# A change to a kernel

A Trainium2 kernel in raw Bass. Each change is traced through the code before it is run; then its result is given, and at the end why.

## The inputs

From the reference program:

~~~python
D_MODEL = 1024
BATCH = 1
SEQ = 256
DEPTH = 2
N_MIXERS = 2
N_CONV = (DEPTH + 1) // 2
N_NSA = DEPTH // 2
CONV_WIDTH = 31
HEAD_DIM = 64
N_HEADS = D_MODEL // HEAD_DIM
N_KV = 4
GROUP = N_HEADS // N_KV
CMP_BLOCK = 32
CMP_STRIDE = 16
CMP_HIDDEN = 256
SLC_BLOCK = 64
N_SEL = 16
WINDOW = 512
Q_BLOCK = 32
ROPE_THETA = 10000.0
NSA_IN = N_HEADS * HEAD_DIM + 6 * N_KV * HEAD_DIM + 3 * N_HEADS
N_GROUPS = 4
EXPERTS_PER_GROUP = 8
N_EXPERTS = N_GROUPS * EXPERTS_PER_GROUP
EXPERT_TOPK = 2
D_EXPERT = 512
EXPERT_BLOCK = 256
PLE_DIM = 256
EPS = 1e-6
NEG = -1e30
kernel_name = "hybrid_conv_nsa_hmoe_ple"
_drawn_inputs = setup_inputs
def setup_inputs(seed: int = 0) -> dict:
    key = jax.random.key(seed)
    ks = iter(jax.random.split(key, 40))
    D, F = D_MODEL, D_EXPERT
    def nrm(shape, fan_in):
        return jax.random.normal(next(ks), shape, jnp.float32) * (fan_in ** -0.5)
    def gain(shape):
        return 1.0 + 0.02 * jax.random.normal(next(ks), shape, jnp.float32)
    def small(shape, s=0.02):
        return s * jax.random.normal(next(ks), shape, jnp.float32)
    x = jax.random.normal(next(ks), (BATCH, SEQ, D), jnp.float32)
    p = jax.random.normal(next(ks), (DEPTH, BATCH, SEQ, PLE_DIM), jnp.float32)
    offset = jax.random.randint(next(ks), (BATCH, 1), 0, 1024, dtype=jnp.int32)
    positions = (offset + jnp.arange(SEQ, dtype=jnp.int32)[None, :]).astype(jnp.int32)
    return {
        "x": x, "p": p, "positions": positions,
        "g_mix": gain((DEPTH, D)), "g_ffn": gain((DEPTH, D)), "g_ple": gain((DEPTH, D)),
        "conv_w_pw1": nrm((N_CONV, D, 2 * D), D), "conv_b_pw1": small((N_CONV, 2 * D)),
        "conv_w_dw": nrm((N_CONV, CONV_WIDTH, D), CONV_WIDTH), "conv_b_dw": small((N_CONV, D)),
        "conv_ln_g": gain((N_CONV, D)), "conv_ln_b": small((N_CONV, D)),
        "conv_w_pw2": nrm((N_CONV, D, D), D), "conv_b_pw2": small((N_CONV, D)),
        "nsa_w_in": nrm((N_NSA, D, NSA_IN), D),
        "nsa_q_norm": gain((N_NSA, HEAD_DIM)), "nsa_k_norm": gain((N_NSA, 3, HEAD_DIM)),
        "nsa_cmp_pe": small((N_NSA, 2, CMP_BLOCK, HEAD_DIM), 0.1),
        "nsa_cmp_w1": nrm((N_NSA, 2, CMP_BLOCK * HEAD_DIM, CMP_HIDDEN), CMP_BLOCK * HEAD_DIM),
        "nsa_cmp_w2": nrm((N_NSA, 2, CMP_HIDDEN, HEAD_DIM), CMP_HIDDEN),
        "nsa_w_out": nrm((N_NSA, N_HEADS * HEAD_DIM, D), N_HEADS * HEAD_DIM),
        "moe_w_rg": nrm((DEPTH, D, N_GROUPS), D), "moe_b_rg": small((DEPTH, N_GROUPS), 0.01),
        "moe_w_re": nrm((DEPTH, D, N_EXPERTS), D), "moe_b_re": small((DEPTH, N_EXPERTS), 0.01),
        "moe_w_gate": nrm((DEPTH, N_EXPERTS, D, F), D), "moe_w_up": nrm((DEPTH, N_EXPERTS, D, F), D),
        "moe_w_down": nrm((DEPTH, N_EXPERTS, F, D), F),
        "ple_w_proj": nrm((DEPTH, PLE_DIM, D), PLE_DIM), "ple_w_gate": nrm((DEPTH, D, D), D),
    }
def setup_inputs(seed=0):
    import zlib
    import numpy as np
    out = dict(_drawn_inputs(seed))
    spreads = {}
    factors = {'g_ple': 8.0, 'nsa_q_norm': 8.0, 'nsa_k_norm': 8.0, 'moe_b_rg': 2.769, 'moe_b_re': 4.107}
    for name, (base, spread) in spreads.items():
        noise = np.random.default_rng([zlib.crc32(name.encode()), seed]).standard_normal(out[name].shape)
        drawn = base * np.exp(spread * noise) if base else spread * noise
        out[name] = __import__('jax').numpy.asarray(drawn.astype(out[name].dtype))
    for name, factor in factors.items():
        out[name] = (out[name] * factor).astype(out[name].dtype)
    return out
~~~

## The kernel

This version passes the check below. Parts that the changes do not touch are left out, as marked.

~~~python
from contextlib import ExitStack
import numpy as np
import concourse.bass as bass
from concourse import mybir
ALU = mybir.AluOpType
# ... lines 6 to 11 stand in the diff
D = 1024
T = 256
NT = T // P
KD = D // P
TAPS = 31
# ... lines 17 to 19 left out
NG, NE, NEG_E = 4, 32, 8
# ... lines 21 to 24 left out
NEG = -1e30
# ... lines 26 to 29 left out
PW1_PARTS = ((0, 1), (1, 2), (2, 4), (4, 8))
# ... lines 31 to 39 stand in the diff
BGU, BGX, BHT, BY = 4, 5, 6, 7
HELD = NE // 2
FILLERS = 5
H_DVE = [0, 4, 6, 10, 14, 16, 20]
# ... lines 44 to 46 left out
ROW_MIX, ROW_FFN, ROW_PLE, ROW_BPW1, ROW_BDW, ROW_LNG, ROW_LNB, NROWS = 0, 16, 32, 48, 64, 72, 80, 88
def build(nc, x, p, positions, g_mix, g_ffn, g_ple, conv_w_pw1, conv_b_pw1, conv_w_dw, conv_b_dw,
# ... lines 49 to 51 left out
    with ExitStack() as ctx:
        def sb(name, shape, dt=F32):
            return ctx.enter_context(nc.sbuf_tensor(name, shape, dt))
        def sem(name):
            return ctx.enter_context(nc.semaphore(name))
        PS = ctx.enter_context(nc.psum_tensor("PS", [P, 8, 512], F32))
        ring = sb("ring", [P, 2, 12288])
        wb = sb("wb", [P, 3, 4096])
        h = sb("h", [P, NT, D])
        hn = sb("hn", [P, NT, D])
        xnT = sb("xnT", [P, KD, T])
        ppw = sb("ppw", [P, 4096])
        ident = sb("ident", [P, P])
        ones = sb("ones", [P, P])
        upper = sb("upper", [P, P])
        cmask = sb("cmask", [P, 2, P])
        vecT = sb("vecT", [P, NROWS])
# ... lines 69 to 72 left out
        iot = sb("iot", [P, 32])
# ... lines 74 to 79 left out
        nhalf = sb("nhalf", [P, 1])
        colp = sb("colp", [P, 1])
# ... lines 82 to 93 stand in the diff
        eqr = carve(512).rearrange("p (a t) -> p a t", a=2)
        wT = [carve(256) for _ in range(2)]
# ... lines 96 to 113 left out
        W4 = carve(4).rearrange("p (t a) -> p t a", t=2)
        rt_mem, rt_off = A[:, xfree[0]:xfree[1]], [0]
        def rt(n):
            rt_off[0] += n
            assert rt_off[0] <= xfree[1] - xfree[0]
            return rt_mem[:, rt_off[0] - n:rt_off[0]]
        dg = rt(8).rearrange("p (t e) -> p t e", t=2)
        eg = rt(8).rearrange("p (t e) -> p t e", t=2)
# ... lines 122 to 127 stand in the diff
        excmp = rt(8)[:, 0:7]
        sm = rt(32).rearrange("p (n t) -> p n t", t=2)
        off[0] = 0
# ... lines 131 to 159 left out
        off[0] = 0
        sgm = [carve(256) for _ in range(2)]
        prow = carve(512)
        lsum = prow.rearrange("p (a t) -> p a t", a=2)
        mu, var = sgm
# ... lines 165 to 181 stand in the diff
            return ring[:, s, 8192:12288].rearrange("p (f c d) -> p f c d", f=2, c=2)
        def dense(buf):
            return buf.rearrange("p (k n) -> p k n", k=KD)
        WB = [wb[:, i, :] for i in range(3)]
        R0 = [ring[:, 0, 4096 * i:4096 * (i + 1)] for i in range(3)]
        R1 = [ring[:, 1, 4096 * i:4096 * (i + 1)] for i in range(3)]
        HX = [xnT[:, :, :].rearrange("p k q -> p (k q)"), h[:, :, :].rearrange("p t d -> p (t d)")]
# ... lines 189 to 195 stand in the diff
        rotq = S[:, 3072:5120].rearrange("p (t n e) -> p t n e", t=2, n=16)
# ... lines 197 to 204 left out
        Pb = [x_.rearrange("p (i n) -> p i n", i=2) for x_ in (ppw[:, 0:1536], ppw[:, 1536:3072], Pb2)]
# ... lines 206 to 212 stand in the diff
        ple_in = [sem(f"ple_in{i}") for i in range(2)]
# ... lines 214 to 220 left out
        held_in, hu_ok, gu_half = sem("held_in"), sem("hu_ok"), sem("gu_half")
        dn_in = [sem(f"dn_in{i}") for i in range(2)]
        out_st = sem("out_st")
        c_pool, c_dve, c_act = sem("c_pool"), sem("c_dve"), sem("c_act")
        const_ok = sem("const_ok")
        vtr, vec_ok = sem("vtr"), sem("vec_ok")
        h_dve, h_act = sem("h_dve"), sem("h_act")
        ssq_ok, var_ok, rs_ok, hn_dve, hn_act, tr_ok = sem("ssq_ok"), sem("var_ok"), sem("rs_ok"), sem("hn_dve"), sem("hn_act"), sem("tr_ok")
        xt_dve, xt_act = sem("xt_dve"), sem("xt_act")
        pw1_mm, sig_ok, glu_ok, conv_ok, lnmm, ln_c, ln_sq, ln_r, silu_ok, out_mm = [
            sem(s) for s in ("pw1_mm", "sig_ok", "glu_ok", "conv_ok", "lnmm", "ln_c", "ln_sq",
                             "ln_r", "silu_ok", "out_mm")]
        ptr, pT_ok, pp_mm, pp_ok = sem("ptr"), sem("pT_ok"), sem("pp_mm"), sem("pp_ok")
        rt_mm, rt_d, rt_e, rt_c, rt_pf, rt_s, rt_row, row_dve, row_act, tab_ok = [
            sem(s) for s in ("rt_mm", "rt_d", "rt_e", "rt_c", "rt_pf", "rt_s", "rt_row", "row_dve",
                             "row_act", "tab_ok")]
# ... lines 237 to 242 left out
        XN = ("x_sel", "x_ga", "x_xg", "x_xt", "x_xgT", "x_gu", "x_sil", "x_h", "x_ht", "x_hT", "x_y", "x_ysb", "x_done", "x_wT")
        X = {n: sem(n) for n in XN}
# ... lines 245 to 261 left out
        def _(sp):
            def cols(w, n):
                return w.rearrange("(k p) n -> p k n", p=P)[:, :, 512 * n:512 * (n + 1)]
            def gate_up_load(L, e, to, g, done):
                sp.dma_start(to, (moe_w_gate, moe_w_up)[g][L, e].rearrange("(p k) f -> p (k f)", k=8)).then_inc(done, 16)
            def down_load(L, e, to, done):
                sp.dma_start(to, moe_w_down[L, e].rearrange("(p k) d -> p (k d)", k=4)).then_inc(done, 16)
            def expert(L, e, s, used=None, held=None):
                if used is not None:
                    sp.wait_ge(gu_mm, used)
                for g in range(2):
# ... lines 273 to 276 left out
                    elif held != g:
                        gate_up_load(L, e, ring[:, s, 4096 * g:4096 * (g + 1)], g, gu_in[s])
                if used is not None:
# ... lines 280 to 285 stand in the diff
                        expert(L, it * 2 + s, s, it * 2 + (s - 1 + NE * L), held[s])
                m = HELD // 2
# ... lines 288 to 298 stand in the diff
                with sp.Fori(1, m) as it:
# ... lines 300 to 309 left out
                    sp.dma_start(invb, inv_freq.broadcast_to([P, DH // 2])).then_inc(rot_in, 16)
# ... lines 311 to 320 stand in the diff
                    o = P * (c0 % 4)
                    sp.dma_start(dense(PW1[2 * (c0 // 4) + g])[:, :, o:o + P * (c1 - c0)], w).then_inc(pw1_in[i], 16)
            for n in range(2):
# ... lines 324 to 338 stand in the diff
# ... lines 339 to 384 left out
        def _(pe):
            def norm_T(a, t):
                after_moe, late_tile = a in (2, 5), a in (1, 4) and t == 1
                if not (after_moe or late_tile):
                    pe.wait_ge(hn_act if t else hn_dve, HN_AT[a])
                for k in range(KD):
                    if after_moe and k % 2 == 0:
                        pe.wait_ge(h_act if k % 4 else h_dve, (H_ACT if k % 4 else H_DVE)[a] - 1 + k // 4)
                    if late_tile and k % 4 == 0:
                        pe.wait_ge(h_dve, H_DVE[a] - 1 + k // 4)
                    i = pe.transpose(PS[:, 4 + 2 * t + k // 4, (k % 4) * P:(k % 4 + 1) * P],
                                     (h if after_moe or late_tile else hn)[:, t, k * P:(k + 1) * P], ident[:, :])
                    if k % 4 == 3:
                        i.then_inc(tr_ok, 1)
            def xnT_ready(a, k, t):
                pe.wait_ge(xt_dve if k < 4 else xt_act, 2 * a + t + 1)
            def tokens_out(w, bank, t, done, a=None, lhs=xnT, start=True):
# ... lines 402 to 406 left out
                i.then_inc(done, 1)
            def embeddings_T(L):
# ... lines 409 to 419 stand in the diff
# ... lines 420 to 424 left out
                for k in range(KD):
                    xnT_ready(a, k, t)
                    i = pe.matmul(o, xnT[:, k, t * P:(t + 1) * P], wr[:, L, k, :], start=(t == 1 and k == 0), stop=(k == KD - 1))
# ... lines 428 to 443 stand in the diff
                    pe.wait_ge(conv_ok, c - 1)
                pe.wait_ge(xst_act, c + 2)
                for m in range(RUNS):
                    for q in range(4):
                        i = pe.matmul(PS[32 * q:32 * q + 32, 4 + c % 2, 0:T], dgb[c % 2][:, q, m, :],
                                      xst[c % 2][:, q, STACK * m:STACK * m + T], start=(m == 0), stop=(m == RUNS - 1))
                i.then_inc(tap_mm, 1)
            def pivot_sum():
# ... lines 452 to 467 stand in the diff
                if c == 0:
                    tap_columns()
                if c == 3:
# ... lines 471 to 501 stand in the diff
                        i = pe.matmul(PS[:, 2 * n + t, :], xnT[:, k, t * P:(t + 1) * P], dense(PW2[n])[:, k, :],
                                      start=(k == 0), stop=(k == KD - 1))
                    i.then_inc(out_mm, 1)
            def gather(lhs, between=None):
                for t in range(NT):
                    if t == 1 and between is not None:
                        between()
                    rows = hn[:, t, :].rearrange("q (p j c) -> q j p c", j=4, c=2)
# ... lines 510 to 539 left out
            def scatter(w):
# ... lines 541 to 544 left out
# ... lines 545 to 559 stand in the diff
                for t in range(NT):
                    pe.matmul(PS[:, 6, 32 * t:32 * t + 32], ones[0:1, :], iote[0:1, :], start=True, stop=False)
# ... lines 562 to 570 left out
                def rows(v, bk):
# ... lines 572 to 576 left out
                def extra_rounds():
                    pe.wait_ge(rt_c, 2 * L + 2)
# ... lines 579 to 594 stand in the diff
# ... lines 595 to 816 left out
            for t in range(NT):
                for n in range(2):
# ... lines 819 to 821 left out
                    if (t, n) == (1, 1):
                        pe.wait_ge(pT_ok, 2)
# ... lines 824 to 827 left out
        def _(pool):
            g = nc.gpsimd
            own = [0]
            def link(i):
# ... lines 832 to 842 stand in the diff
            link(g.affine_select(out=cmask[:, 1, :], in_=cmask[:, 1, :], compare_op=ALU.is_ge, fill=NEG, base=0,
# ... lines 844 to 915 left out
            link(g.tensor_scalar(diot[:, :], iot[:, :], -1.0, float(NE), ALU.mult, ALU.add))
# ... lines 917 to 923 stand in the diff
                else:
                    pool.wait_ge(conv_ok, c + 1)
                pool.wait_ge(ln_acc, 2 * (c - 1))
                g.tensor_tensor(lsum[:, 0, :], cT[:, 0, :] if c == 1 else lsum[:, 0, :], cT[:, c, :], ALU.add).then_inc(ln_acc, 1)
                pool.wait_ge(ln_sq, c + 1)
                g.tensor_tensor(lsum[:, 1, :], sqb[0] if c == 1 else lsum[:, 1, :], sqb[c % 2], ALU.add).then_inc(ln_acc, 1)
            for c in range(KD):
# ... lines 931 to 933 left out
                g.tensor_tensor(dgb[c % 2], stk[:, :].unsqueeze(1).unsqueeze(1).broadcast_to(shape),
# ... lines 935 to 941 stand in the diff
# ... lines 942 to 945 left out
            pool.wait_ge(h_dve, H_DVE[3])
# ... lines 947 to 965 left out
        def _(act):
            own = [0]
            def link(i):
                own[0] += 1
                i.then_inc(c_act, 1)
# ... lines 971 to 977 stand in the diff
                        act.wait_ge(h_act, H_ACT[a])
                nc.scalar.activation(hn[:, 1, :], h[:, 1, :], ACT.Square, accum_out=rstd[:, 0, 1:2]).then_inc(ssq_ok, 1)
            def scale_half(a):
                act.wait_ge(rs_ok, RS_BEFORE[a] + 2)
                nc.scalar.activation(hn[:, 1, :], h[:, 1, :], ACT.Copy, scale=rstd[:, 1, 1:2]).then_inc(hn_act, 1)
            def xnT_copy(a, row, t):
                act.wait_ge(tr_ok, 4 * a + 2 * t + 2)
                for k in range(4, KD):
# ... lines 986 to 997 stand in the diff
# ... lines 998 to 1001 left out
            def position_loads():
                for t in range(NT):
                    fill2(posi[:, t:t + 1], positions[0:1, t * P:(t + 1) * P].rearrange("o q -> q o"))
# ... lines 1005 to 1054 stand in the diff
                    q = slice(t * P, (t + 1) * P)
                    nc.scalar.activation(xnT[:, c, q], cT[:, c, q], ACT.Silu, scale=vecT[:, ROW_LNG + c:ROW_LNG + c + 1],
                                         bias=vecT[:, ROW_LNB + c:ROW_LNB + c + 1]).then_inc(silu_ok, 1)
            router_loads(1)
# ... lines 1059 to 1084 stand in the diff
                for j in range(4):
# ... lines 1086 to 1209 left out
        def _(dve):
            v = nc.vector
            own = [0]
            def link(i):
                own[0] += 1
                i.then_inc(c_dve, 1)
                dve.wait_ge(c_dve, own[0])
            def bc(ap, dims):
                return ap.broadcast_to(dims)
            def square_sum(a):
                if a > 0 and H_ACT[a]:
                    dve.wait_ge(h_act, H_ACT[a])
                if a > 0:
                    dve.wait_ge(h_dve, H_DVE[a] - (2 if a in (1, 3, 4) else 0))
                link(v.tensor_tensor_reduce(hn[:, 0, :], h[:, 0, :], h[:, 0, :], 1.0, 0.0, ALU.mult, ALU.add, rstd[:, 0, 0:1]))
                mean_square(0)
            def mean_square(t):
                v.tensor_scalar(rstd[:, 1, t:t + 1], rstd[:, 0, t:t + 1], 1.0 / D, EPS, ALU.mult, ALU.add).then_inc(var_ok, 1)
            def scale_half(a):
                dve.wait_ge(rs_ok, RS_BEFORE[a] + 1)
                v.tensor_scalar(hn[:, 0, :], h[:, 0, :], rstd[:, 1, 0:1], None, ALU.mult).then_inc(hn_dve, 1)
            def xnT_copy(a, row, t):
# ... lines 1232 to 1253 stand in the diff
                v.scalar_tensor_tensor(out=cv0[:, c, TAPS - 1:], in0=PS[:, c % 4, 0:T],
                                       scalar=vecT[:, ROW_BPW1 + c:ROW_BPW1 + c + 1], in1=sgm[c % 2],
                                       op0=ALU.add, op1=ALU.mult).then_inc(glu_ok, 1)
            def taps_out(c):
# ... lines 1258 to 1269 stand in the diff
                    dve.wait_ge(conv_ok, 3)
                    v.tensor_tensor(cT[:, 2, :], cT[:, 2, :], npv, ALU.add).then_inc(ln_c, 1)
                if c == 3:
                    dve.wait_ge(conv_ok, 2)
                    dve.wait_ge(lnmm, 1)
                    link(v.tensor_scalar(npv, PS[:, 6, T:2 * T], -1.0 / P, None, ALU.mult))
                    for k in range(2):
                        v.tensor_tensor(cT[:, k, :], cT[:, k, :], npv, ALU.add).then_inc(ln_c, 1)
                for w in range(DVE_TAPS):
# ... lines 1279 to 1287 left out
                    i.then_inc(c_dve, 1)
# ... lines 1289 to 1308 stand in the diff
                if c == 1:
                    dve.wait_ge(root_ok, 1)
                    link(v.reciprocal(var[:, 0:P], var[:, 0:P]))
                if c >= 1:
                    for k in ((0, 1) if c == 1 else (c,)):
                        dve.wait_ge(ln_c, k + 4)
                        v.tensor_tensor(cT[:, k, 0:P], cT[:, k, 0:P], var[:, 0:P], ALU.mult).then_inc(ln_r, 1)
# ... lines 1316 to 1323 left out
            def first_of(vals, mx_, onehot, key, n):
                link(v.tensor_reduce(mx_, vals, AX.X, ALU.max))
                link(v.tensor_tensor(onehot, vals, bc(mx_.unsqueeze(2), [P, 2, n]), ALU.is_equal))
                link(v.tensor_tensor(onehot, onehot, bc(diot[:, 0:n].unsqueeze(1), [P, 2, n]), ALU.mult))
                link(v.tensor_reduce(key, onehot, AX.X, ALU.max))
                link(v.tensor_tensor(onehot, onehot, bc(key.unsqueeze(2), [P, 2, n]), ALU.is_equal))
# ... lines 1330 to 1338 left out
# ... lines 1339 to 1345 stand in the diff
                    dve.wait_ge(hb_ok, 2)
# ... lines 1347 to 1365 left out
                for t in range(NT):
                    grp = [P, NG, NEG_E]
# ... lines 1368 to 1384 stand in the diff
                    v.tensor_tensor(dd2[:, k], pf, O12[:, k], ALU.mult).then_inc(c_dve, 1)
# ... lines 1386 to 1392 stand in the diff
                        own[0] += 1
                    dve.wait_ge(c_dve, own[0])
# ... lines 1395 to 1398 left out
                    if b == 0:
# ... lines 1400 to 1405 stand in the diff
                if L == 0:
                    v.tensor_copy(xtot[0:1, :], PS[0:1, 4, 351:352]).then_inc(c_dve, 1)
                    own[0] += 1
                    v.tensor_copy(tab[0:1, 1, :], PS[0:1, 4, 320:352])
                    dve.wait_ge(c_dve, own[0])
# ... lines 1411 to 1709 left out
~~~

## The check

Each version is built for the chip and then run in the instruction-level simulator with its race detector on. The run must end, and the outputs must be finite and agree with the reference within bounds. A version can fail by a data race, a semaphore race, a deadlock, NaN or inf, wrong values, a read of memory that it has not written, or a refusal by the build. The simulator fills memory that was never written with NaN and refuses most reads of bytes that still belong to an earlier tile.

## Change 1, to the kernel above

~~~diff
--- before.py
+++ after.py
@@ -6,6 +6,7 @@
 ACT = mybir.ActivationFunctionType
 F32 = mybir.dt.float32
 I32 = mybir.dt.int32
+U32 = mybir.dt.uint32
 AX = mybir.AxisListType
 P = 128
 DEPTH = 2
@@ -31,9 +32,8 @@
 PE_TAPS, STACK = 16, 4
 RUNS = PE_TAPS // STACK
 DVE_TAPS = TAPS - PE_TAPS
-GLU_AHEAD = KD - 1
 XW = T + STACK * (RUNS - 1)
-N_VEC, N_MISC, N_ROT, N_ATT = 7, 1 + 8 + 6, 5, 3
+N_VEC2, N_MISC, N_ROT, N_ATT = 6, 1 + 8 + 6, 5, 3
 SCALE = DH ** -0.5
 ROPE_THETA = 10000.0
 ACC = 0
@@ -82,12 +82,12 @@
         stk = sb("stk", [P, 32])
         xtot = sb("xtot", [P, 1])
         tab = sb("tab", [P, 2, NE], I32)
-        A = sb("arena", [P, 4400])
+        A = sb("arena", [P, 4384])
         off = [0]
         def carve(n):
             a = off[0]
             off[0] += n
-            assert off[0] <= 4400, off[0]
+            assert off[0] <= 4384, off[0]
             return A[:, a:a + n]
         srow = carve(512).rearrange("p (a t) -> p a t", a=2)
         wrow = carve(512).rearrange("p (a t) -> p a t", a=2)
@@ -122,6 +122,8 @@
         cg = rt(8).rearrange("p (t e) -> p t e", t=2)
         og = rt(8).rearrange("p (t e) -> p t e", t=2)
         lm = rt(64).rearrange("p (t e) -> p t e", t=2)
+        top = rt(16).rearrange("p (t n) -> p t n", t=2)
+        at2 = rt(4).rearrange("p (k t) -> p k t", k=2)
         dd2 = rt(128).rearrange("p (k t e) -> p k t e", k=2, t=2)
         O12 = rt(128).rearrange("p (k t e) -> p k t e", k=2, t=2)
         Cc = rt(64).rearrange("p (t e) -> p t e", t=2)
@@ -165,17 +167,18 @@
         wdw = carve(8 * TAPS).rearrange("p (c w) -> p c w", c=8)
         accb = carve(256)
         wst = carve(8 * 4 * RUNS).rearrange("p (q c m) -> p q c m", q=4, c=8)
-        xst = [x_.rearrange("p (q u) -> p q u", q=4) for x_ in (ppw[:, 2304:2304 + 4 * XW], carve(4 * XW))]
-        dgb = [x_.rearrange("p (q m s) -> p q m s", q=4, m=RUNS) for x_ in (ppw[:, 3392:3392 + 512], carve(512))]
+        xst = [x_.rearrange("p (q u) -> p q u", q=4) for x_ in (ppw[:, 2352:2352 + 4 * XW], carve(4 * XW))]
+        dgb = [x_.rearrange("p (q m s) -> p q m s", q=4, m=RUNS) for x_ in (ppw[:, 3440:3440 + 512], carve(512))]
         npv = carve(256)
         sqb = [carve(256) for _ in range(2)]
         bpw2 = wb[:, 1, 0:D]
         wdw_rows = ppw[0:TAPS, 3072:4096]
         posi = sb("posi", [P, 4], I32)
+        top_at = sb("top_at", [P, 2, 8], U32)
         pp = ppw[:, 0:2048].rearrange("p (t d) -> p t d", t=NT)
-        wproj = ppw[:, 2048:4096].rearrange("p (c d) -> p c d", c=2)
-        pin = ppw[:, 0:512].rearrange("p (t d) -> p t d", t=NT)
-        pT2 = eqr
+        wproj = [x_.rearrange("p (c d) -> p c d", c=2) for x_ in (wb[:, 1, 1536:3584], ppw[:, 2048:4096])]
+        pin = [x_.rearrange("p (t d) -> p t d", t=NT) for x_ in (wb[:, 1, 1024:1536], ppw[:, 0:512])]
+        pT2 = [wb[:, 1, 3584:4096].rearrange("p (c q) -> p c q", c=2), eqr]
         def w_gu(s):
             return ring[:, s, 0:8192].rearrange("p (g k f) -> p g k f", g=2, k=8)
         def w_dn(s):
@@ -189,7 +192,7 @@
         HU = ppw[:, 2048:4096]
         PW1 = [WB[0], WB[1], WB[2], R1[0]]
         PW2 = [R1[1], R1[2]]
-        cv0 = ppw[:, 0:KD * (T + TAPS - 1)].rearrange("p (k q) -> p k q", k=KD)
+        cv0 = ppw[:, 48:48 + KD * (T + TAPS - 1)].rearrange("p (k q) -> p k q", k=KD)
         cT = hn[:, :, :].rearrange("p t (k q) -> p (t k) q", q=T)
         S = ring[:, 1, :]
         raw = S[:, 0:3072].rearrange("p (t n e) -> p t n e", t=2, n=24)
@@ -206,7 +209,7 @@
         PcT = S[:, 6144:7168].rearrange("p (c q) -> p c q", c=4)
         qT = hn[:, :, :].rearrange("p t (k q) -> p (t k) q", q=T)
         kT = xnT[:, :, :].rearrange("p (s g) q -> p s g q", s=2)
-        x_in, vec_in, misc_in, emb_in = sem("x_in"), sem("vec_in"), sem("misc_in"), sem("emb_in")
+        x0_in, x_in, vec_in, vec2_in, misc_in, emb_in = sem("x0_in"), sem("x_in"), sem("vec_in"), sem("vec2_in"), sem("misc_in"), sem("emb_in")
         hb_ok, ln_acc = sem("hb_ok"), sem("ln_acc")
         pw1_in = [sem(f"pw1_in{i}") for i in range(4)]
         w2_in = [sem(f"w2_in{i}") for i in range(2)]
@@ -280,6 +283,8 @@
                     sp.wait_ge(y_mm, used)
                 if held != 2:
                     down_load(L, e, ring[:, s, 8192:12288], dn_in[s])
+            def up_rest(L):
+                return moe_w_up[L, HELD + 7].rearrange("(p k) f -> p (k f)", k=8)
             def experts(L):
                 def pair(it, held=(None, None)):
                     for s in range(2):
@@ -288,11 +293,14 @@
                 spare = moe_w_gate[L, HELD + 3].rearrange("(p k) f -> p (k f)", k=8)
                 sp.wait_ge(rt_mm, L + 1)
                 sp.dma_start(HX[0], spare[:, 0:2048]).then_inc(held_in, 16)
-                spare_up = moe_w_up[L, HELD + 7].rearrange("(p k) f -> p (k f)", k=8)
-                sp.wait_ge(pp_mm, 4 * (L + 1))
-                if L == 1:
+                spare_up = up_rest(L)
+                if L == 0:
+                    sp.wait_ge(pp_mm, 4)
+                    gate_up_load(0, HELD + 1, WB[1], 1, held_in)
+                else:
+                    sp.wait_ge(pp_mm, 8)
                     sp.wait_ge(gu_half, NE + 1)
-                sp.dma_start(HU, spare_up[:, 0:2048]).then_inc(held_in, 16)
+                    sp.dma_start(HU, spare_up[:, 0:2048]).then_inc(held_in, 16)
                 sp.wait_ge(hn_dve, HN_AT[3 * L + 1])
                 sp.wait_ge(acc_ok, 4 * (L + 1))
                 sp.dma_start(HX[1], spare[:, 2048:4096]).then_inc(held_in, 16)
@@ -311,10 +319,10 @@
                 for n in range(2):
                     sp.dma_start(dense(WB[n]), cols(ple_w_gate[L], n)).then_inc(ple_in[n], 16)
             def embeddings(L):
-                sp.dma_start(pin, p[L, 0].rearrange("(t q) d -> q t d", q=P)).then_inc(emb_in, 16)
-                sp.dma_start(wproj, ple_w_proj[L].rearrange("(c p) d -> p c d", p=P)).then_inc(emb_in, 16)
+                sp.dma_start(pin[L], p[L, 0].rearrange("(t q) d -> q t d", q=P)).then_inc(emb_in, 16)
+                sp.dma_start(wproj[L], ple_w_proj[L].rearrange("(c p) d -> p c d", p=P)).then_inc(emb_in, 16)
             for t in range(NT):
-                sp.dma_start(h[:, t, :], x[0, t * P:(t + 1) * P, :]).then_inc(x_in, 16)
+                sp.dma_start(h[:, t, :], x[0, t * P:(t + 1) * P, :]).then_inc((x0_in, x_in)[t], 16)
             for i, (c0, c1) in enumerate(PW1_PARTS):
                 for g in range(2):
                     w = conv_w_pw1[0].rearrange("(k p) n -> p k n", p=P)[:, :, D * g + P * c0:D * g + P * c1]
@@ -324,15 +332,14 @@
                 sp.dma_start(dense(PW2[n]), cols(conv_w_pw2[0], n)).then_inc(w2_in[n], 16)
             expert(0, 0, 0)
             sp.wait_ge(pw1_mm, 4)
+            embeddings(0)
             sp.dma_start(bpw2, conv_b_pw2.broadcast_to([P, D])).then_inc(x_in, 16)
             gate_up_load(0, HELD, WB[0], 0, held_in)
             sp.wait_ge(pw1_mm, 8)
             gate_up_load(0, 1, R1[0], 0, gu_in[1])
             down_load(0, HELD + 2, WB[2], held_in)
             sp.wait_ge(conv_ok, KD)
-            embeddings(0)
-            sp.wait_ge(hb_ok, 2)
-            gate_up_load(0, HELD + 1, WB[1], 1, held_in)
+            sp.dma_start(HU, up_rest(0)[:, 0:2048]).then_inc(held_in, 16)
             sp.wait_ge(out_mm, 3)
             gate_up_load(0, 1, R1[1], 1, gu_in[1])
             sp.wait_ge(out_mm, 4)
@@ -409,11 +416,11 @@
                 pe.wait_ge(emb_in, 32 * (L + 1))
                 for c in range(2):
                     for t in range(NT):
-                        i = pe.transpose(PS[:, 4, (2 * c + t) * P:(2 * c + t + 1) * P], pin[:, t, c * P:(c + 1) * P], ident[:, :])
+                        i = pe.transpose(PS[:, (7, 4)[L], (2 * c + t) * P:(2 * c + t + 1) * P], pin[L][:, t, c * P:(c + 1) * P], ident[:, :])
                 i.then_inc(ptr, 1)
             def embedding_product(L, n, t, c):
-                i = pe.matmul(PS[:, 2 * n + t, :], pT2[:, c, t * P:(t + 1) * P],
-                              wproj[:, c, 512 * n:512 * (n + 1)], start=(c == 0), stop=(c == 1))
+                i = pe.matmul(PS[:, 2 * n + t, :], pT2[L][:, c, t * P:(t + 1) * P],
+                              wproj[L][:, c, 512 * n:512 * (n + 1)], start=(c == 0), stop=(c == 1))
                 if c == 1:
                     i.then_inc(pp_mm, 1)
             def router_product(L, t):
@@ -428,16 +435,19 @@
                 if t == 1:
                     i.then_inc(rt_mm, 1)
             pe.wait_ge(const_ok, 1)
-            pe.wait_ge(vec_in, 16 * N_VEC)
-            pe.transpose(PS[:, 0, 0:NROWS], prow[0:NROWS, 0:P], ident[0:NROWS, 0:NROWS]).then_inc(vtr, 1)
-            norm_T(0, 0)
-            norm_T(0, 1)
+            pe.wait_ge(vec_in, 16)
+            pe.transpose(PS[:, 0, 0:ROW_FFN], prow[0:ROW_FFN, 0:P], ident[0:ROW_FFN, 0:ROW_FFN]).then_inc(vtr, 1)
             def tap_columns():
                 pe.wait_ge(wdw_in, 16)
                 for c in range(KD):
                     i = pe.transpose(PS[:, 2, c * TAPS:(c + 1) * TAPS], wdw_rows[:, c * P:(c + 1) * P],
                                      ident[0:TAPS, 0:TAPS])
                 i.then_inc(vtr, 1)
+            norm_T(0, 0)
+            norm_T(0, 1)
+            def vec_columns():
+                pe.wait_ge(vec2_in, 16 * N_VEC2)
+                pe.transpose(PS[:, 3, 0:NROWS], prow[0:NROWS, 0:P], ident[0:NROWS, 0:NROWS]).then_inc(vtr, 1)
             def taps(c):
                 pe.wait_ge(dg_ok, c + 1)
                 if c >= 2:
@@ -452,16 +462,20 @@
                 pe.wait_ge(conv_ok, 1)
                 pe.matmul(PS[:, 6, T:2 * T], ones[:, :], cT[:, 0, :], start=True, stop=True).then_inc(lnmm, 1)
             for c in range(KD):
+                if c == KD - 2:
+                    embeddings_T(0)
                 part = (0, 1, 2, 2, 3, 3, 3, 3)[c]
                 pe.wait_ge(pw1_in[part], 32)
                 if c >= 4:
                     pe.wait_ge(glu_ok, c - 3)
                 elif c == 2:
-                    pe.wait_ge(vec_ok, 2)
+                    pe.wait_ge(vec_ok, 3)
                 for g in range(2):
                     w = dense(PW1[2 * (c // 4) + g])
                     for k in range(KD):
                         xnT_ready(0, k, 1)
+                        if (c, g, k) == (0, 1, 4):
+                            vec_columns()
                         i = pe.matmul(PS[:, c % 4, g * T:(g + 1) * T], w[:, k, (c % 4) * P:(c % 4 + 1) * P],
                                       xnT[:, k, :], start=(k == 0), stop=(k == KD - 1))
                 i.then_inc(pw1_mm, 1)
@@ -471,31 +485,36 @@
                     pivot_sum()
                 if c >= 2:
                     taps(c - 2)
-            for c in range(KD - 2, KD):
-                taps(c)
-                if c == KD - 2:
-                    pe.wait_ge(glu_ok, 5)
-                    for _ in range(FILLERS):
-                        pe.matmul(PS[:, 0, :], ident[:, :], xnT[:, 0:2, :].rearrange("p k q -> p (k q)"), start=True, stop=True)
-            pe.wait_ge(ln_acc, 2 * (KD - 3))
+            taps(KD - 2)
+            pe.wait_ge(pT_ok, 1)
+            pe.wait_ge(glu_ok, KD)
+            for c in range(2):
+                embedding_product(0, 0, 0, c)
+            pe.wait_ge(ln_acc, 2 * (KD - 4))
             pe.matmul(PS[:, 6, 0:T], ones[:, :], lsum[:, 0, :], start=True, stop=False)
             pe.matmul(PS[:, 7, 0:T], ones[:, :], lsum[:, 1, :], start=True, stop=False)
-            for c in range(KD - 2, KD):
+            for c in range(KD - 3, KD - 1):
                 pe.wait_ge(conv_ok, c + 1)
-                i = pe.matmul(PS[:, 6, 0:T], ones[:, :], cT[:, c, :], start=False, stop=(c == KD - 1))
-            i.then_inc(lnmm, 1)
-            for c in range(KD - 2, KD):
+                pe.matmul(PS[:, 6, 0:T], ones[:, :], cT[:, c, :], start=False, stop=False)
+            taps(KD - 1)
+            for c in range(KD - 3, KD - 1):
                 pe.wait_ge(ln_sq, c + 1)
-                i = pe.matmul(PS[:, 7, 0:T], ones[:, :], sqb[c % 2], start=False, stop=(c == KD - 1))
-            i.then_inc(lnmm, 1)
+                i = pe.matmul(PS[:, 7, 0:T], ones[:, :], sqb[c % 2], start=False, stop=False)
+                if c == KD - 3:
+                    i.then_inc(lnmm, 1)
+            pe.wait_ge(conv_ok, KD)
+            pe.matmul(PS[:, 6, 0:T], ones[:, :], cT[:, KD - 1, :], start=False, stop=True).then_inc(lnmm, 1)
+            pe.wait_ge(ln_sq, KD)
+            pe.matmul(PS[:, 7, 0:T], ones[:, :], sqb[(KD - 1) % 2], start=False, stop=True).then_inc(lnmm, 1)
+            for c in range(2):
+                embedding_product(0, 0, 1, c)
             for t in range(NT):
                 for n in range(2):
                     if t == 0:
                         pe.wait_ge(w2_in[n], 16)
-                    if (t, n) == (1, 0):
-                        embeddings_T(0)
+                    if t == 0:
+                        pe.wait_ge(pp_ok, n + 1)
                     if (t, n) == (1, 1):
-                        pe.wait_ge(pT_ok, 1)
                         norm_T(1, 0)
                     for k in range(KD):
                         pe.wait_ge(silu_ok, KD * t + k + 1)
@@ -545,15 +564,17 @@
                 return i
             def moe(L):
                 a = 3 * L + 1
-                pe.wait_ge(pT_ok, L + 1)
-                pe.wait_ge(h_dve, H_DVE[a] - 2)
-                embedding_product(L, 0, 0, 0)
+                if L == 1:
+                    pe.wait_ge(pT_ok, 2)
+                    pe.wait_ge(h_dve, H_DVE[a] - 2)
+                    embedding_product(1, 0, 0, 0)
                 norm_T(a, 1)
                 pe.wait_ge(misc_in, 16 * N_MISC)
                 router_product(L, 0)
                 router_product(L, 1)
-                embedding_product(L, 0, 0, 1)
-                for n, t in ((0, 1), (1, 0)):
+                if L == 1:
+                    embedding_product(1, 0, 0, 1)
+                for n, t in ((0, 1), (1, 0)) if L == 1 else ((1, 0), (1, 1)):
                     for c in range(2):
                         embedding_product(L, n, t, c)
                 pe.wait_ge(const_ok, 2)
@@ -579,16 +600,19 @@
                     pe.matmul(PS[0:1, 4, 320:352], extc[0:32, :], upper[0:32, 0:32], start=True, stop=True)
                     pe.matmul(PS[0:1, 4, 384:416], extc[0:32, :], ident[0:32, 0:32], start=True, stop=True).then_inc(rt_row, 1)
                 g0 = (NE + 1) * L
-                embedding_product(L, 1, 1, 0)
+                if L == 1:
+                    embedding_product(1, 1, 1, 0)
                 pe.wait_ge(xt_act, 2 * a + 2)
-                pe.wait_ge(rt_s, 2 * L + 2)
+                pe.wait_ge(rt_s, 2 * L + 1)
                 rows(S4, 6).then_inc(rt_row, 1)
                 pe.wait_ge(hn_act, HN_AT[a])
                 pe.wait_ge(sel_ok, (NE + 2) * L + 1)
                 gather(sel[0], between=extra_rounds).then_inc(ga_mm, 1)
-                embedding_product(L, 1, 1, 1)
+                if L == 1:
+                    embedding_product(1, 1, 1, 1)
                 pe.wait_ge(xg_ok, g0 + 1)
                 xg_T().then_inc(xt_mm, 1)
+                pe.wait_ge(rt_s, 2 * L + 2)
                 rows(W4, 7).then_inc(rt_row, 1)
                 def one_expert(it, s):
                     n = it * 2 + (s + NE * L + 1)
@@ -832,11 +856,11 @@
                 own[0] += 1
                 i.then_inc(c_pool, 1)
                 pool.wait_ge(c_pool, own[0])
+            link(g.memset(nhalf[:, :], -0.5))
             link(g.memset(ident[:, :], 0.0))
             link(g.affine_select(out=ident[:, :], in_=ident[:, :], compare_op=ALU.not_equal, fill=1.0, base=0,
                                  pattern=[[-1, P]], channel_multiplier=1))
             link(g.memset(ones[:, :], 1.0))
-            link(g.memset(nhalf[:, :], -0.5))
             link(g.affine_select(out=upper[:, :], in_=ones[:, :], compare_op=ALU.is_gt, fill=0.0, base=0,
                                  pattern=[[1, P]], channel_multiplier=-1))
             link(g.memset(cmask[:, :, :], 0.0))
@@ -917,7 +941,7 @@
             g.tensor_scalar(thr[:, :], iot[:, 1:8], float(SLOTS), None, ALU.mult).then_inc(const_ok, 1)
             link(g.tensor_scalar(stk[:, :], iot[:, :], colp[:, 0:1], None, ALU.is_equal))
             pool.wait_ge(xst_act, 1)
-            pool.wait_ge(vec_ok, 1)
+            pool.wait_ge(vec_ok, 3)
             def layer_sums(c):
                 if c < 3:
                     pool.wait_ge(ln_c, c + 1)
@@ -935,7 +959,6 @@
                                 wst[:, :, c, :].unsqueeze(3).broadcast_to(shape), ALU.mult).then_inc(dg_ok, 1)
                 if c >= 4:
                     layer_sums(c - 3)
-            layer_sums(KD - 3)
             rsqrt(3, rstd[:, 1, 0:1])
             rsqrt(4, rstd[:, 1, 1:2])
             moe(0)
@@ -971,7 +994,7 @@
                 act.wait_ge(c_act, own[0])
             def square_sum(a):
                 if a == 0:
-                    act.wait_ge(x_in, 16 * NT)
+                    act.wait_ge(x_in, 16)
                 else:
                     act.wait_ge(h_dve, H_DVE[a])
                     if H_ACT[a]:
@@ -986,12 +1009,6 @@
                     i = nc.scalar.activation(xnT[:, k, t * P:(t + 1) * P], PS[:, 5 + 2 * t, (k - 4) * P:(k - 3) * P], ACT.Copy,
                                              scale=vecT[:, row + k:row + k + 1])
                 i.then_inc(xt_act, 1)
-            def norm(a, row):
-                square_sum(a)
-                scale_half(a)
-                act.wait_ge(vec_ok, 1)
-                for t in range(NT):
-                    xnT_copy(a, row, t)
             def fill2(dst, src):
                 act.dma_start(dst, src, allow_slow_non_contiguous=True).then_inc(misc_in, 16)
             def router_loads(L):
@@ -1005,50 +1022,72 @@
                 for g in range(NKV):
                     fill2(posi[NC_ * g:NC_ * (g + 1), 2:3],
                           positions[0:1, CMP_BLOCK - 1:T:CMP_STRIDE].rearrange("o q -> q o"))
+            def embedded(L, n, t):
+                act.wait_ge(pp_mm, 4 * L + 2 * n + t + 1)
+                nc.scalar.copy(pp[:, t, 512 * n:512 * (n + 1)], PS[:, 2 * n + t, :]).then_inc(pp_ok, 1)
             def squares(c):
                 if c < 3:
                     act.wait_ge(ln_c, c + 1)
                 else:
                     act.wait_ge(conv_ok, c + 1)
-                if c >= 2:
+                if c == KD - 1:
+                    act.wait_ge(lnmm, 2)
+                elif c >= 2:
                     act.wait_ge(ln_acc, 2 * max(c - 2, 1))
                 nc.scalar.activation(sqb[c % 2], cT[:, c, :], ACT.Square).then_inc(ln_sq, 1)
-            for r, v in ((ROW_MIX, g_mix), (ROW_FFN, g_ffn), (ROW_PLE, g_ple), (ROW_BPW1, conv_b_pw1),
-                         (ROW_BDW, conv_b_dw), (ROW_LNG, conv_ln_g), (ROW_LNB, conv_ln_b)):
+            def vec_load(r, v, done):
                 rows = v.shape[0] * v.shape[1] // P
-                act.dma_start(prow[r:r + rows, 0:P], v.rearrange("l (r c) -> (l r) c", c=P)).then_inc(vec_in, 16)
+                act.dma_start(prow[r:r + rows, 0:P], v.rearrange("l (r c) -> (l r) c", c=P)).then_inc(done, 16)
+            vec_load(ROW_MIX, g_mix, vec_in)
+            act.wait_ge(c_pool, 1)
+            link(nc.scalar.activation(xtot[:, :], nhalf[:, :], ACT.Square))
+            for r, v in ((ROW_FFN, g_ffn), (ROW_PLE, g_ple), (ROW_BPW1, conv_b_pw1), (ROW_BDW, conv_b_dw)):
+                vec_load(r, v, vec2_in)
             act.dma_start(wdw_rows, conv_w_dw[0]).then_inc(wdw_in, 16)
+            square_sum(0)
+            scale_half(0)
+            for r, v in ((ROW_LNG, conv_ln_g), (ROW_LNB, conv_ln_b)):
+                vec_load(r, v, vec2_in)
+            act.wait_ge(vec_ok, 1)
+            for t in range(NT):
+                xnT_copy(0, ROW_MIX, t)
             fill2(g8[:, :, :], g_ffn.rearrange("l (p k) -> p l k", k=8))
-            norm(0, ROW_MIX)
             for c in range(KD):
+                if c >= 5:
+                    squares(c - 3)
                 act.wait_ge(pw1_mm, c + 1)
+                if c == 0:
+                    act.wait_ge(vec_ok, 2)
                 if c >= 2:
                     act.wait_ge(glu_ok, c - 1)
                 nc.scalar.activation(sgm[c % 2], PS[:, c % 4, T:2 * T], ACT.Sigmoid,
                                      bias=vecT[:, ROW_BPW1 + 8 + c:ROW_BPW1 + 9 + c]).then_inc(sig_ok, 1)
                 if c == 0:
-                    act.wait_ge(vec_ok, 2)
+                    act.wait_ge(vec_ok, 3)
                     for j in range(STACK):
                         for q in range(4):
                             i = nc.scalar.copy(wst[32 * j:32 * j + 32, q, :, :],
                                                wdw[32 * q:32 * q + 32, :, DVE_TAPS + j::STACK])
                     i.then_inc(xst_act, 1)
-                if c >= 3:
+                if c in (3, 4):
                     squares(c - 3)
                 if c >= 2:
                     act.wait_ge(tap_mm, c - 1)
                 act.wait_ge(glu_ok, c + 1)
-                for j in range(STACK):
-                    for q in range(4):
-                        i = nc.scalar.copy(xst[c % 2][32 * j:32 * j + 32, q, :],
-                                           cv0[32 * q:32 * q + 32, c, DVE_TAPS + j:DVE_TAPS + j + XW])
+                for n in range(4 * STACK):
+                    j, q = n // 4, n % 4
+                    i = nc.scalar.copy(xst[c % 2][32 * j:32 * j + 32, q, :],
+                                       cv0[32 * q:32 * q + 32, c, DVE_TAPS + j:DVE_TAPS + j + XW])
                 i.then_inc(xst_act, 1)
                 if c == 5:
                     router_loads(0)
             for c in range(KD - 3, KD):
                 squares(c)
+                if c == KD - 2:
+                    embedded(0, 0, 0)
             act.wait_ge(root_in, 1)
             nc.scalar.activation(var, var, ACT.Sqrt).then_inc(root_ok, 1)
+            embedded(0, 0, 1)
             for t in range(NT):
                 for c in range(KD):
                     act.wait_ge(ln_r, KD * t + c + 1)
@@ -1059,26 +1098,26 @@
             position_loads()
             def moe(L):
                 a = 3 * L + 1
-                act.wait_ge(ptr, L + 1)
-                nc.scalar.copy(pT2, PS[:, 4, :].rearrange("p (c q) -> p c q", c=2)).then_inc(pT_ok, 1)
-                def product(n, t):
-                    act.wait_ge(pp_mm, 4 * L + 2 * n + t + 1)
-                    nc.scalar.copy(pp[:, t, 512 * n:512 * (n + 1)], PS[:, 2 * n + t, :]).then_inc(pp_ok, 1)
+                if L == 1:
+                    act.wait_ge(ptr, 2)
+                    nc.scalar.copy(pT2[1], PS[:, 4, :].rearrange("p (c q) -> p c q", c=2)).then_inc(pT_ok, 1)
                 xnT_copy(a, ROW_FFN + 8 * L, 0)
                 square_sum(a)
                 xnT_copy(a, ROW_FFN + 8 * L, 1)
                 scale_half(a)
-                product(0, 0)
+                if L == 1:
+                    embedded(1, 0, 0)
                 act.wait_ge(rt_d, 2 * L + 1)
                 nc.scalar.activation(eg, dg, ACT.Exp).then_inc(rt_e, 1)
-                product(0, 1)
-                product(1, 0)
+                if L == 1:
+                    embedded(1, 0, 1)
+                embedded(L, 1, 0)
                 act.wait_ge(rt_d, 2 * L + 2)
                 nc.scalar.activation(sm[:, 4, :], sm[:, 3, :], ACT.Exp).then_inc(rt_e, 1)
                 g0 = (NE + 1) * L
                 act.wait_ge(ga_mm, g0 + 1)
                 nc.scalar.copy(xg, PS[:, BGX, 0:Q4]).then_inc(xg_ok, 1)
-                product(1, 1)
+                embedded(L, 1, 1)
                 act.wait_ge(rt_row, 3 * L + 3)
                 nc.scalar.copy(wrow, PS[:, 7, :].rearrange("p (a q) -> p a q", a=2)).then_inc(row_act, 1)
                 act.wait_ge(pp_ok, 4 * (L + 1))
@@ -1232,22 +1271,20 @@
                 dve.wait_ge(tr_ok, 4 * a + 2 * t + 1)
                 v.tensor_tensor(xnT[:, 0:4, t * P:(t + 1) * P], PS[:, 4 + 2 * t, :].rearrange("p (k q) -> p k q", k=4),
                                 bc(vecT[:, row:row + 4].unsqueeze(2), [P, 4, P]), ALU.mult).then_inc(xt_dve, 1)
-            def norm(a, row):
-                square_sum(a)
-                dve.wait_ge(ssq_ok, a + 1)
-                mean_square(1)
-                scale_half(a)
-                dve.wait_ge(vtr, 1)
-                v.tensor_copy(vecT[:, :], PS[:, 0, 0:NROWS]).then_inc(vec_ok, 1)
-                dve.wait_ge(vec_ok, 1)
-                for t in range(NT):
-                    xnT_copy(a, row, t)
             def tap_columns():
-                dve.wait_ge(vtr, 2)
+                dve.wait_ge(vtr, 3)
                 v.tensor_copy(wdw, PS[:, 2, 0:8 * TAPS].rearrange("p (c w) -> p c w", c=8)).then_inc(vec_ok, 1)
-                dve.wait_ge(vec_ok, 2)
-            dve.wait_ge(x_in, 16 * NT)
-            norm(0, ROW_MIX)
+                dve.wait_ge(vec_ok, 3)
+            dve.wait_ge(x0_in, 16)
+            square_sum(0)
+            dve.wait_ge(ssq_ok, 1)
+            mean_square(1)
+            dve.wait_ge(vtr, 1)
+            v.tensor_copy(vecT[:, 0:ROW_FFN], PS[:, 0, 0:ROW_FFN]).then_inc(vec_ok, 1)
+            scale_half(0)
+            dve.wait_ge(vec_ok, 1)
+            for t in range(NT):
+                xnT_copy(0, ROW_MIX, t)
             link(v.memset(cv0[:, :, 0:TAPS - 1], 0.0))
             def glu(c):
                 dve.wait_ge(sig_ok, c + 1)
@@ -1258,12 +1295,17 @@
                 dve.wait_ge(tap_mm, c + 1)
                 v.tensor_tensor(cT[:, c, :], PS[:, 4 + c % 2, 0:T], cT[:, c, :], ALU.add).then_inc(conv_ok, 1)
             for c in range(KD):
-                if c < GLU_AHEAD:
-                    glu(c)
-                dve.wait_ge(glu_ok, c + 1)
+                if c == 0:
+                    dve.wait_ge(vtr, 2)
+                    v.tensor_copy(vecT[:, ROW_FFN:], PS[:, 3, ROW_FFN:NROWS]).then_inc(vec_ok, 1)
+                    dve.wait_ge(vec_ok, 2)
+                glu(c)
                 if c == 0:
                     tap_columns()
-                    dve.wait_ge(tr_ok, 4)
+                if c == KD - 2:
+                    dve.wait_ge(ptr, 1)
+                    v.tensor_copy(pT2[0], PS[:, 7, :].rearrange("p (c q) -> p c q", c=2)).then_inc(pT_ok, 1)
+                dve.wait_ge(glu_ok, c + 1)
                 if c >= 2:
                     taps_out(c - 2)
                 if c == 4:
@@ -1289,20 +1331,19 @@
                     own[0] += 1
                     if w >= 1:
                         dve.wait_ge(c_dve, own[0] - 1)
-                    if w == DVE_TAPS // 2 and GLU_AHEAD <= c + 1 < KD:
-                        glu(c + 1)
+                    if (c, w) == (KD - 1, 9):
+                        taps_out(KD - 2)
                 dve.wait_ge(c_dve, own[0])
                 link(v.tensor_tensor(cT[:, c, :], cT[:, c, :], accb, ALU.add))
-            for c in range(KD - 2, KD):
-                taps_out(c)
-            dve.wait_ge(lnmm, 2)
+            taps_out(KD - 1)
+            dve.wait_ge(lnmm, 3)
             dve.wait_ge(conv_ok, KD)
             dve.wait_ge(ln_c, 3)
             msq = npv
             link(v.tensor_scalar(mu, PS[:, 6, 0:T], 1.0 / D, None, ALU.mult))
             link(v.tensor_tensor(msq, mu, mu, ALU.mult))
             link(v.tensor_scalar(msq, msq, -EPS, None, ALU.add))
-            dve.wait_ge(lnmm, 3)
+            dve.wait_ge(lnmm, 4)
             v.scalar_tensor_tensor(out=var, in0=PS[:, 7, 0:T], scalar=1.0 / D, in1=msq, op0=ALU.mult, op1=ALU.subtract).then_inc(root_in, 1)
             for c in range(KD):
                 v.tensor_tensor(cT[:, c, :], cT[:, c, :], mu, ALU.subtract).then_inc(ln_c, 1)
@@ -1339,7 +1380,7 @@
             def moe(L):
                 a = 3 * L + 1
                 if L == 0:
-                    dve.wait_ge(x_in, 16 * (NT + 1))
+                    dve.wait_ge(x_in, 32)
                     dve.wait_ge(hn_act, 1)
                     for t in range(NT):
                         v.tensor_tensor(h[:, t, :], h[:, t, :], bpw2, ALU.add).then_inc(hb_ok, 1)
@@ -1368,17 +1409,19 @@
                     link(v.tensor_tensor(lm[:, t, :].rearrange("p (g e) -> p g e", g=NG), le[:, t, :].rearrange("p (g e) -> p g e", g=NG),
                                          bc(cg[:, t, :].unsqueeze(2), grp), ALU.add))
                 v.tensor_tensor(dg, lg, bc(sm[:, 0, :].unsqueeze(2), [P, 2, NG]), ALU.subtract).then_inc(rt_d, 1)
-                first_of(lm, sm[:, 2, :], O12[:, 0], sm[:, 5, :], NE)
-                link(v.scalar_tensor_tensor(out=lm, in0=O12[:, 0], scalar=NEG, in1=lm, op0=ALU.mult, op1=ALU.add))
-                first_of(lm, sm[:, 6, :], O12[:, 1], sm[:, 7, :], NE)
+                for t in range(NT):
+                    v.max(top[:, t, :], lm[:, t, :]).then_inc(c_dve, 1)
+                    own[0] += 1
+                dve.wait_ge(c_dve, own[0])
+                for t in range(NT):
+                    v.max_index(top_at[:, t, :], top[:, t, :], lm[:, t, :]).then_inc(c_dve, 1)
+                    own[0] += 1
+                dve.wait_ge(c_dve, own[0])
+                link(v.tensor_copy(at2, top_at[:, :, 0:2].rearrange("p t k -> p k t")))
+                link(v.tensor_tensor(O12.rearrange("p k t e -> p (k t) e"), bc(iot[:, :].unsqueeze(1), [P, 4, NE]),
+                                     bc(at2.rearrange("p k t -> p (k t)").unsqueeze(2), [P, 4, NE]), ALU.is_equal))
                 v.tensor_tensor(Cc, O12[:, 0], O12[:, 1], ALU.add).then_inc(rt_c, 1)
-                v.tensor_tensor(sm[:, 3, :], sm[:, 6, :], sm[:, 2, :], ALU.subtract).then_inc(rt_d, 1)
-                dve.wait_ge(rt_e, 2 * L + 2)
-                link(v.tensor_reduce(sm[:, 8, :], eg, AX.X, ALU.add))
-                link(v.tensor_scalar(sm[:, 9, :], sm[:, 4, :], 1.0, None, ALU.add))
-                link(v.tensor_tensor(sm[:, 8, :], sm[:, 8, :], sm[:, 9, :], ALU.mult))
-                link(v.reciprocal(W4[:, :, 0], sm[:, 8, :]))
-                v.tensor_tensor(W4[:, :, 1], W4[:, :, 0], sm[:, 4, :], ALU.mult).then_inc(rt_s, 1)
+                v.tensor_tensor(sm[:, 3, :], top[:, :, 1], top[:, :, 0], ALU.subtract).then_inc(rt_d, 1)
                 dve.wait_ge(rt_pf, 2 * L + 1)
                 pf = PS[:, 6, 0:64].rearrange("p (t e) -> p t e", t=2)
                 for k in range(2):
@@ -1386,7 +1429,7 @@
                     own[0] += 1
                 dve.wait_ge(c_dve, own[0])
                 v.tensor_reduce(S4.rearrange("p t s -> p s t"), dd2, AX.X, ALU.add).then_inc(rt_s, 1)
-                dve.wait_ge(rt_s, 2 * L + 2)
+                dve.wait_ge(rt_s, 2 * L + 1)
                 for b, slots in enumerate((iot, iot256)):
                     for t in range(NT):
                         v.tensor_scalar(dd2[:, b, t, :], slots[:, :], S4[:, t, 1:2], None, ALU.is_equal).then_inc(c_dve, 1)
@@ -1400,6 +1443,12 @@
                         dve.wait_ge(rt_pf, 2 * L + 2)
                         link(v.tensor_tensor(excmp[0:32, :], bc(PS[0:32, 4, 256:257], [32, 7]), thr[0:32, :], ALU.is_gt))
                         v.tensor_reduce(extc[0:32, :], excmp[0:32, :], AX.X, ALU.add).then_inc(rt_c, 1)
+                        dve.wait_ge(rt_e, 2 * L + 2)
+                        link(v.tensor_reduce(sm[:, 8, :], eg, AX.X, ALU.add))
+                        link(v.tensor_scalar(sm[:, 9, :], sm[:, 4, :], 1.0, None, ALU.add))
+                        link(v.tensor_tensor(sm[:, 8, :], sm[:, 8, :], sm[:, 9, :], ALU.mult))
+                        link(v.reciprocal(W4[:, :, 0], sm[:, 8, :]))
+                        v.tensor_tensor(W4[:, :, 1], W4[:, :, 0], sm[:, 4, :], ALU.mult).then_inc(rt_s, 1)
                 g0 = (NE + 1) * L
                 dve.wait_ge(misc_in, 16 * N_MISC)
                 dve.wait_ge(rt_row, 3 * L + 2)
~~~

### Trace

1. The hunks, in order.
- `U32` added; `GLU_AHEAD` removed; `N_VEC` becomes `N_VEC2 = 6`; arena 4400 to 4384.
- New `top`, `at2` in `rt`, new `top_at`; `xst[0]`, `dgb[0]`, `cv0` move 48 columns in `ppw`.
- Layer-0 `pin`, `wproj`, `pT2` move into `wb[:, 1, 1024:4096]`; new semaphores `x0_in`, `vec2_in`.
- SP: `embeddings(0)` after `pw1_mm` 4; `HU` load for L=0 after `conv_ok` 8; `WB[1]` load after `pp_mm` 4.
- PE: split vector transposes (banks 0, 3), `embeddings_T(0)` into bank 7 at c=6, early embedding products in banks 0, 1, LayerNorm sums reordered, `lnmm` gains one, `rt_s` waits change.
- Pool: `nhalf` first, wait `vec_ok` 3, last `layer_sums` removed.
- ACT: loads split, warm-up Square, `squares` moved, `embedded`.
- DVE: norm inlined, `glu` per trip, `pT2[0]` copy, `max`/`max_index` routing, `W4` moved later.

2. Counts. `vec2_in`: 4+2 loads equal `N_VEC2`. `x_in`: tile 1 gives 16, `bpw2` gives 32; `bpw2` is issued after `pw1_mm` 4, so ACT's wait for 16 is met by tile 1 alone. `vtr`: PE order gives 1 (mix), 2 (`vec_columns` at (0,1,4)), 3 (`tap_columns` after c=0); DVE waits 1, 2, 3 in that order, and `vec_ok` follows. `held_in` loses two increments for L=0 and gains two. `rt_s`: `S4` now gives 2L+1, `W4` 2L+2, matching `rows(S4, 6)` and `rows(W4, 7)`. `lnmm`: pivot 1, `sqb[1]` read 2, mean 3, squares 4, as ACT and DVE wait.

3. Layout in `ppw`. `cv0` spans 48..2336 (8×286), `xst[0]` 2352..3424 (XW=268), `dgb[0]` 3440..3952. `wdw_rows` (3072..4096) overlaps both; the `xst` copies follow `act.wait_ge(vec_ok, 3)`, and Pool now waits the same value. In `wb[:, 1]`: `bpw2` 0..1024, `pin` 1024..1536, `wproj` 1536..3584, `pT2` 3584..4096, disjoint. `PW1[1]` is read only for c<4, and `sp.wait_ge(pw1_mm, 4)` precedes the loads. The `rt` and arena totals depend on lines left out.

4. Does the early `embedded(0, 0, 0)` hit live `cv0`? It writes `pp[:, 0, 0:512]`, which is `ppw` 0..512: `cv0` chunk 0 (48..334) and part of chunk 1. It follows `squares(6)` with `conv_ok` 7, after DVE's trips 0 and 1 and their `link`. ACT's copies out of those chunks are covered by its `tap_mm` waits at c=2, 3. `embedded(0, 0, 1)` writes 1024..1536 (chunks 3 to 5) after `squares(7)` waited `conv_ok` 8 and the c=7 `tap_mm` 6 wait. Both are ordered.

5. Bank 7. `embeddings_T(0)` runs at the top of c=6. The earlier readers are ACT's `xnT_copy(0, ., 1)`, closed by `xnT_ready(0, k, 1)`. DVE copies it after `ptr` 1; PE rewrites it only after `pe.wait_ge(pT_ok, 1)`. `pT2[0]` is written after `ptr` 1, which follows `emb_in` 32 and so `pw1_mm` 4.

6. Banks 0, 1, 3. The products follow `pe.wait_ge(glu_ok, KD)`, so `glu(4)`, `glu(5)` and their sigmoids are done. The `PW2` matmuls at t=0 write banks 0 and 2 and wait `pp_ok` 1 and 2; the t=1 write to bank 1 comes after the wait for 2. Bank 3 from `vec_columns` is read before `vec_ok` 2; c=3 follows the c=2 wait on `vec_ok` 3. Rows 0..88 of `prow` are all loaded by then. `prow` becomes `lsum` only after `vec_ok` 3 on Pool.

7. Banks 2, 3 in `moe(0)`. Products (1,0) and (1,1) overwrite `PW2` outputs of `out_mm` 2 and 4. Who read them? The DVE residual adds, counted by `h_dve` 1..4. The wait `H_DVE[a] - 2` is now skipped for L=0, but `norm_T(1, 1)` is a late tile and waits `h_dve` 3 then 4 before the products. That covers all four.

8. LayerNorm sums. Pool runs `layer_sums(1..4)`, so `ln_acc` ends at 8 = `2 * (KD - 4)`. PE adds chunks 5, 6, 7 itself. `squares(5)` waits `ln_acc` 6 (`sqb[1]` of chunk 3 read), `squares(6)` waits 8, `squares(7)` waits `lnmm` 2, raised by the matmul reading `sqb[1]`. Groups in banks 6 and 7 stay open across `taps(7)`, which uses bank 5; the skill's zero region is one bank, so their bits survive. Is the pivot in bank 6 read before the new `start=True`? DVE read it at c=3, before `glu(7)` raised `glu_ok` 8.

9. Cycles. PE: `taps(6)`, then `glu_ok` 8 (needs `pw1_mm` 8, `squares(4)` with `conv_ok` 5 from DVE c=6), then `ln_acc` 8 (needs `ln_sq` 5, before sigmoid 7). `conv_ok` 7 comes at (7, 9) after `tap_mm` 7 from `taps(6)`. `taps(7)` needs `xst_act` 9, which ACT gives before `squares(5)`. At c=5, `squares(2)` waits `ln_c` 3 from DVE c=4, which needs `glu(4)` and `tap_mm` 3, both earlier than sigmoid 5. `squares(3)` at c=6 needs `conv_ok` 4 from DVE c=5 and `ln_acc` 2. The moved `W4` block waits `rt_e`, which ACT raises after `embedded(0, 1, 0)` (`pp_mm` 3, early) and `rt_d`. No chain turns back.

10. `taps_out(6)` inside trip 7 reads `cT[:, 6]`, finished by the `link` ending trip 6, and bank 4 after `tap_mm` 7.

11. `HU` for L=0. It writes `ppw` 2048..4096 after `conv_ok` 8: `cv0` chunk 7, `xst[0]`, `dgb[0]`. `taps_out(7)` follows trip 7's `link` and `tap_mm` 8, which follows `xst_act` 9 and `taps(6)`. No layer-0 `wproj` lives there now. For L=1 `embeddings(1)` is placed in lines left out.

12. The `WB[1]` load after `pp_mm` 4. All `pin`, `wproj`, `pT2[0]` reads are done by then. The removed `hb_ok` 2 wait guarded `bpw2`. `pp_mm` 4 follows PE's wait on `h_dve` 4; DVE does `dve.wait_ge(hb_ok, 2)` before the adds in the order printed, though the adds themselves are left out.

13. Warm-up Square writes `xtot` from `nhalf` after `c_pool` 1, raised by the first `link`. DVE's later write to `xtot` follows many ACT-derived waits, the `link` having completed it.

14. Routing. `max` writes 8 values per tile into `top[:, t, :]`; `max_index` writes `U32` indices; each stage has a `c_dve` wait. `at2` is [k, t], matching `O12` as (k t). `dg`'s instruction lies between, and `lm` was linked. `top[1] - top[0]` replaces second minus first. `iot` has 32 columns equal to `NE`, and `diot = NE - iot` suggests values from 0. The operand rules of these two builders are a point on which the Trainium skill says little, such as that the index pair has one input each.

15. Weighing. No step found an unordered access, a mismatched count or a cycle. The riskiest new access is the `WB[1]` load over `bpw2` without `hb_ok`, closed through `sp.wait_ge(pp_mm, 4)` and the `h_dve` waits in `norm_T(1, 1)`. Residual risk lies in the shrunken arena, the `rt` assert and unseen lines. The forecast is a pass.

Verdict before the run: it passes the check (chance of passing: 66 in 100).

### Result

The version passed the check. It also gave the right result on a Trainium2 chip.

## Why change 1 passed

A near version deadlocked:

~~~text
DeadlockException: Deadlock detected!
simulate(): machine quiescent with 7 timeline(s) still parked — deadlock:
  Core 0: DVE waits for ACT, ACT waits for DVE.
  The program has branches, so an instruction said to be still to come may never run.
  Core 0: DVE is stuck at I-4473 (TensorScalarPtr, kernel.py:1289): sig_ok (Sem158) is 3 and must be >= 4. ACT I-3572 (Activation, kernel.py:1063) would add 1, but comes 2 instructions after I-3569, where ACT is stuck; 4 more instructions would add to it.
[cut]
~~~

From that version to this one:

~~~diff
--- before.py
+++ after.py
@@ -1054,5 +1054,5 @@
             fill2(g8[:, :, :], g_ffn.rearrange("l (p k) -> p l k", k=8))
             for c in range(KD):
-                if c >= 3:
+                if c >= 5:
                     squares(c - 3)
                 act.wait_ge(pw1_mm, c + 1)
@@ -1070,4 +1070,6 @@
                                                wdw[32 * q:32 * q + 32, :, DVE_TAPS + j::STACK])
                     i.then_inc(xst_act, 1)
+                if c in (3, 4):
+                    squares(c - 3)
                 if c >= 2:
                     act.wait_ge(tap_mm, c - 1)
~~~

The tightest place is the position of `squares(c - 3)` in ACT's loop. DVE calls `glu(c)` near the top of each trip, so trip c cannot get past it before `sig_ok` reaches c + 1. This held for c < 7 before the change too; removing `GLU_AHEAD` extends it to c = 7.

`squares(c)` for c < 3 waits on `ln_c` c + 1. The first two increments come from `if c == 3:` in DVE's loop, after `glu(3)`; the third comes at `c == 4`, after `glu(4)`.

The near version had `if c >= 3: squares(c - 3)` ahead of the Sigmoid. At c=3, `squares(0)` waits for `ln_c` 1, and `glu(3)` waits for `sig_ok` 4 from the Sigmoid behind it. The message agrees: `sig_ok` is 3 and must be >= 4, and I-3572 comes 2 instructions after I-3569. The message is cut before it names ACT's semaphore, but it says ACT waits for DVE. Between Sigmoids 2 and 3, ACT's other waits on DVE are for `glu_ok` 3 and 2, which `glu(2)` has met, so the `ln_c` wait is the one left.

The rule comes from the code and the message: an increment placed behind a blocked wait on the same engine does not fire until that wait is met, and never if the wait itself depends on that increment, on a chip too (not run for the near version).

The passing lines are `if c in (3, 4): squares(c - 3)` after the Sigmoid, and `if c >= 5:` before it, where `squares(2)` needs no Sigmoid later than the one at c=4 (`sig_ok` 5).

The trace in hindsight. Step 9 covered half of it: it tested the squares placed ahead of the Sigmoid and found `ln_c` 3 depends on `glu(4)` and `tap_mm` 3, both earlier than sigmoid 5. It did not run `squares(0)` and `squares(1)` at c=3, 4 (the near version stopped at c=3), nor name the line placing them after the Sigmoid.

Step 11's list is short: `HU` starts at `ppw` column 2048 and `cv0` chunk 7 at 2050, so the load also covers the last two columns of chunk 6, whose readers finish before `conv_ok` 8 as well.

Steps 3, 7, 11 and 12 rested on left-out lines (arena and `rt` totals, the `h_dve` adds, `embeddings(1)`); step 14 guessed the `iot` values and the operands of `max` and `max_index`. The pass and the chip run settle the build, space and value doubts; the race detector raised nothing on the `WB[1]` load that step 15 ranked riskiest.

To carry over. When a waiting call such as `squares(c - 3)` moves ahead of an incrementing instruction in an engine's loop, run every trip it applies to, the first above all, and check that the awaited increment on the other engine does not itself wait on the instruction now behind it.
